# A change to a kernel

A Trainium2 kernel in raw Bass. Each change is traced through the code before it is run; then its result is given, and at the end why.

## The inputs

From the reference program:

~~~python
D_MODEL = 2048
BATCH = 1
SEQ = 256
DEPTH = 1
CHUNK = 64
N_META = 16
Q_BLOCK = 128
N_BRANCH = 2
BRANCH_WIDTH = D_MODEL // 2
HD_A = 128
H_A = BRANCH_WIDTH // HD_A
KV_A = H_A // 2
ROT_A = HD_A // 4
H_IDX = D_MODEL // 128
D_IDX = 64
ROT_IDX = D_IDX // 4
TOPK_MAX = 256
DK_B = 128
H_B = BRANCH_WIDTH // DK_B
DV_B = BRANCH_WIDTH // H_B
ROPE_THETA = 500000.0
EPS = 1e-6
SPLIT_SIZES = (H_A * HD_A, KV_A * HD_A, KV_A * HD_A, BRANCH_WIDTH,
               H_IDX * D_IDX, D_IDX, H_IDX,
               H_B * DK_B, H_B * DK_B, H_B * DV_B, BRANCH_WIDTH,
               N_BRANCH * D_MODEL)
N_IN = sum(SPLIT_SIZES)
GRID_W = 64
HEAD_DIM = 128
N_Q_HEADS = 8
N_KV_HEADS = 2
Q_PER_KV = N_Q_HEADS // N_KV_HEADS
ATTN_W = N_Q_HEADS * HEAD_DIM
KV_W = N_KV_HEADS * HEAD_DIM
ROPE_THETA_2 = 10000.0
HYENA_W = D_MODEL - ATTN_W
HYENA_GROUPS = 8
HYENA_ORDER = 2
SHORT_TAPS = 3
FILTER_EMB = 33
FILTER_HIDDEN = 64
DECAY_TARGET = 1e-2
FAST_DECAY_PCT = 0.3
def setup_inputs(seed=0):
    out = dict(first_inputs(seed))
    for name, value in second_inputs(seed + 1).items():
        if name != "x":
            out[name + "_2"] = value
    return out
def setup_inputs(seed=0):
    import zlib
    import numpy as np
    out = dict(_drawn_inputs(seed))
    spreads = {}
    factors = {'hgrn_lb_logits': 8.0,
     'norm_g': 3.246,
     'q_norm_g': 8.0,
     'k_norm_g': 8.0,
     'idx_k_norm_g': 5.973,
     'hgrn_out_norm_g': 17.35,
     'b_gate_2': 64.0,
     'hy_conv_b_2': 52.792,
     'flt_b1_2': 64.0,
     'flt_b2_2': 64.0,
     'flt_b3_2': 64.0,
     'flt_freq_2': 64.0,
     'q_norm_g_2': 37.091,
     'k_norm_g_2': 28.661,
     'mix_norm_g_2': 2.901,
     'flt_w1_2': 8.0,
     'flt_w2_2': 8.0,
     'flt_w3_2': 8.0,
     'flt_w4_2': 8.0,
     'ffn_norm_g_2': 8.0}
    for name, (base, spread) in spreads.items():
        noise = np.random.default_rng([zlib.crc32(name.encode()), seed]).standard_normal(out[name].shape)
        drawn = base * np.exp(spread * noise) if base else spread * noise
        out[name] = __import__('jax').numpy.asarray(drawn.astype(out[name].dtype))
    for name, factor in factors.items():
        out[name] = (out[name] * factor).astype(out[name].dtype)
    return out
~~~

## The kernel

This version passes the check below. Parts that the changes do not touch are left out, as marked.

~~~python
import math
from contextlib import ExitStack
import numpy as np
import concourse.bass as bass
from concourse import mybir
F32 = mybir.dt.float32
F32R = mybir.dt.float32r
I32 = mybir.dt.int32
ALU = mybir.AluOpType
ACT = mybir.ActivationFunctionType
AX_X = mybir.AxisListType.X
P = 128
D = 2048
T = 256
NT = T // P
META = 16
TM = META + T
KEYS = ((0, 72), (72, 72), (144, 128))
KT = D // P
W = 512
EPS = 1e-6
BW = D // 2
BKT = BW // P
HA, KVA, HD = 8, 4, 128
HI, DI = 16, 64
TOPK = 64
CHUNK = 64
ROT_A, ROT_I = HD // 4, DI // 4
THETA_1, THETA_2 = 500000.0, 10000.0
HB = 8
N_FIRST, N_STAGES, N_CONSTS, N_LATER = 2, 19, 7, 5
LEVELS = 7
C_QA, C_KA, C_VA, C_ZA, C_QI, C_KI = 0, 1024, 1536, 2048, 3072, 4096
C_WI, C_QB, C_FB, C_IB, C_ZB, C_GATES = 4160, 4176, 5200, 6224, 7248, 8272
HQ2, HKV2 = 8, 2
U_W = 3 * BW
PROJ2_W = U_W + BW + 2 * HKV2 * HD
FEATS, HID = 33, 64
D_FF = 5632
FKT = D_FF // P
GRID_W = 64
NEG, TAKEN, BIG = -2.0e38, -3.0e38, 1.0e30
ROUND = 12582912.0
PI_1 = 3.140625
PI_2 = float((np.array([math.pi - PI_1], np.float32).view(np.uint32) & np.uint32(0xFFFFF000)).view(np.float32)[0])
PI_3 = float(np.float32(math.pi - PI_1 - PI_2))
def hybrid_layers(nc, a, out):
    ctx = ExitStack()
    with ctx:
        base = 4224
        spot = [base]
        def at(name, shape, dt, offset):
            return nc.alloc_sbuf_tensor_at(name, shape, dt, offset=offset)
        def place(name, shape, dt=F32):
            t = at(name, shape, dt, spot[0])
            spot[0] += -(-4 * int(np.prod(shape[1:])) // 32) * 32
            return t
# ... lines 58 to 66 stand in the diff
        vec_a = place("vec_a", [P, 96])
        vec_b = place("vec_b", [P, 74])
        vec_c = place("vec_c", [P, 37])
        g_q = place("g_q", [P, HD])
        g_k = place("g_k", [P, HD])
        g_i = place("g_i", [P, DI])
        g_o = place("g_o", [P, HD])
        g_q2 = place("g_q2", [P, HD])
# ... lines 75 to 81 stand in the diff
        ones = place("ones", [P, 1])
        ms = place("ms", [P, 16])
        rt = place("rt", [P, 16])
        rs = place("rs", [P, 16])
        nw = place("nw", [P, 16])
        rx = place("rx", [P, 4])
        sm = place("sm", [P, 3, 4])
        lb = place("lb", [P, 3, HB])
        feat_sum = place("feat_sum", [P, P])
        w1_hi = place("w1_hi", [P, FEATS + 1], F32R)
# ... lines 92 to 97 stand in the diff
        rope_q = place("rope_q", [P, NT, 4, ROT_A // 2])
        rope_k = place("rope_k", [P, NT, 4, ROT_A // 2])
# ... lines 100 to 110 stand in the diff
        hf_lo = at("hf_lo", [P, KT - 2, T], F32R, f_at + 18 * KB + LINE)
        assert f_at + 32 * KB + LINE <= x1_at
        hm_hi = at("hm_hi", [P, KT, T], F32R, f_at + 64)
        hm_lo = at("hm_lo", [P, KT, T], F32R, f_at + 64 + 16 * KB)
        y_hi = at("y_hi", [P, 2, BKT, T], F32R, y0 + 64)
        y_lo = at("y_lo", [P, 2, BKT, T], F32R, y0 + 16 * KB + 64)
        kw_raw = at("kw_raw", [P, KT, DI + HI], F32, y0)
        kw_hi = at("kw_hi", [P, KT, DI + HI], F32R, y0 + 5 * KB)
# ... lines 119 to 125 stand in the diff
        stage_a = at("stage_a", [96, P], F32, d0 + 40 * KB)
        stage_b = at("stage_b", [74, P], F32, d0 + 41 * KB)
        stage_c = at("stage_c", [37, P], F32, d0 + 42 * KB)
        z = at("z", [P, NT, D], F32, d0)
        sq = at("sq", [P, W], F32, x1_at + 13 * KB)
        v = at("v", [P, len(KEYS), KVA * HD], F32, d0 + 16 * KB)
        fbt = at("fbt", [P, HB, TM], F32, d0 + 21 * KB + 512)
        ib = at("ib", [P, NT, BW], F32, d0 + 30 * KB)
        ibm = at("ibm", [META, BW], F32, d0 + 38 * KB)
        FM_SLOTS = 3
        ibt = at("ibt", [P, FM_SLOTS, TM], F32, d0 + 42 * KB)
# ... lines 137 to 165 stand in the diff
        hq = at("hq", [P, 4, T], F32, g0 + 3 * 4352)
        ql = at("ql", [P, 4, T], F32, g0 + 3 * 4352 + 4096)
        kl = at("kl", [P, 4, T], F32, g0 + 3 * 4352 + 2 * 4096)
        attn = at("attn", [P, NT, 4, P], F32, g0 + 3 * 4352 + 3 * 4096)
        state = at("state", [P, 4, P], F32, g0 + 3 * 4352 + 4 * 4096)
        klm = at("klm", [P, 4, META], F32, g0 + 3 * 4352 + 4 * 4096 + 2048)
        kd = at("kd", [P, 4, P], F32, d0 + 16 * KB)
        kdm = at("kdm", [META, 4, P], F32, d0 + 18 * KB)
        merged = at("merged", [P, NT, D], F32, d0 + 22 * KB)
        sg = at("sg", [P, 2, NT, W], F32, d0 + 38 * KB)
        sg_early = at("sg_early", [P, 2, 2, NT, W], F32, x1_at)
        mt = at("mt", [P, NT, W], F32, d0 + 46 * KB)
        junk2 = at("junk2", [P, D], F32, h_at)
        x1t_hi0 = at("x1t_hi0", [P, 4, T], F32R, d0 - LINE)
        x1t_lo0 = at("x1t_lo0", [P, 4, T], F32R, d0 + 4 * KB - LINE + 64)
        x1t = at("x1t", [P, 3, 2, 4, T], F32R, d0 + 8 * KB)
        filt = at("filt", [P, 2, 4, W], F32, d0 + 60 * KB)
        f_arg = at("f_arg", [P, P], F32, d0)
        f_n = at("f_n", [P, P], F32, d0 + 512)
        f_m = at("f_m", [P, P], F32, d0 + 1024)
        f_r = at("f_r", [P, P], F32, d0 + 1536)
        f_h = at("f_h", [P, P], F32, d0 + 2048)
        f_w2 = at("f_w2", [P, P], F32, d0 + 2560)
        f_w3 = at("f_w3", [P, P], F32, d0 + 3072)
        f_w4 = at("f_w4", [P, 2 * BW], F32, d0 + 4 * KB)
        decay = at("decay", [P, NT, BW], F32, d0 + 12 * KB)
# ... lines 192 to 201 stand in the diff
        uq = at("uq", [P, 2, NT, W], F32, h_at + 8 * KB)
        zt = at("zt", [P, NT, BW], F32, h_at + 8 * KB)
        sq2 = at("sq2", [P, W], F32, h_at + 16 * KB)
        u = at("u", [P, 2, 2, T], F32, d0 + 32 * KB)
        dgm = at("dgm", [P, T], F32, d0 + 46 * KB)
        onesm = at("onesm", [P, P], F32, d0 + 47 * KB)
        ukv = at("ukv", [P, NT, W], F32, d0 + 40 * KB)
        kt2 = at("kt2", [P, HKV2, T], F32, d0 + 44 * KB)
        p2 = at("p2", [P, 2, 2, T], F32, d0 + 46 * KB)
        pt2 = at("pt2", [P, 2, 2, NT, P], F32, d0 + 50 * KB)
        spec = at("spec", [P, 4, W], F32, d0 + 48 * KB)
# ... lines 213 to 219 stand in the diff
        mt2 = at("mt2", [P, 4, T], F32, h_at + 16 * KB)
        hid = at("hid", [P, FKT, T], F32, d0)
        hid_junk = at("hid_junk", [P, D], F32, d0)
        st_hi = at("st_hi", [P, 2, 4, T], F32R, d0 + 44 * KB + 64)
        st_lo = at("st_lo", [P, 2, 4, T], F32R, d0 + 52 * KB + 64)
        gact = at("gact", [P, 4, T], F32, d0 + 60 * KB + LINE)
        hact = at("hact", [P, 4, T], F32, d0 + 64 * KB + LINE)
        dg2 = at("dg2", [P, T], F32, d0 + 68 * KB + LINE)
        onesq2 = at("onesq2", [P, P], F32, d0 + 70 * KB)
        zf = at("zf", [P, 3, 3, P], F32, x1_at)
        prod = at("prod", [P, 3, P], F32, x1_at + 4608)
        rest = at("rest", [P, 3, P], F32, x1_at + 6144)
        part = at("part", [P, 3, P], F32, x1_at + 7680)
        names = ["total", "shift", "lost", "lost2"]
        gp = {n: at(n, [P, P], F32, x1_at + 9216 + 512 * i) for i, n in enumerate(names)}
        ps = [ctx.enter_context(nc.psum_tensor(f"ps{i}", [P, W], F32)) for i in range(8)]
        def sem(name):
            return ctx.enter_context(nc.semaphore(name))
        consts_in = sem("consts_in")
        later_in = sem("later_in")
        stages_in = sem("stages_in")
        squared = sem("squared")
        rs_ready = sem("rs_ready")
        turn_lo = sem("turn_lo")
        turn_hi = sem("turn_hi")
        turn_done = sem("turn_done")
        kw_stage = sem("kw_stage")
        kw_in = sem("kw_in")
        first_in = sem("first_in")
        x_in = [sem(f"x_in{c}") for c in range(4)]
        meta_in = sem("meta_in")
        meta_stage = sem("meta_stage")
        raw_first = sem("raw_first")
        first_hi = sem("first_hi")
        first_lo = sem("first_lo")
        warm_ready = sem("warm_ready")
        raw_in = [sem(f"raw_in{s}") for s in range(4)]
        split_hi = sem("split_hi")
        split_lo = sem("split_lo")
        half_done = sem("half_done")
        chunk_kept = sem("chunk_kept")
# ... lines 261 to 276 left out
        act_step = sem("act_step")
# ... lines 278 to 322 left out
        hb_prod = sem("hb_prod")
# ... lines 324 to 398 left out
        CHUNKS2 = [U_W, U_W + W, U_W + BW] + [W * i for i in U_ORDER]
# ... lines 400 to 430 left out
        H_BANK = [2 + k % 6 for k in range(KT)]
        IDX_AT = QI_AT[1] + 7
        IDX_UNITS = [(0, list(range(e + 6 * u, min(e + 6 * u + 6, HI), 2))) for u in range(3) for e in range(2)] \
            + [(1, [h]) for h in range(HI)]
# ... lines 435 to 455 left out
        assert HG_AT[0] >= ZB_AT + 4 and TOP_AT[1] + 8 < ATT_AT + 2 * HA and HG_END[1] + 10 <= 8 * Q_P1
# ... lines 457 to 507 left out
        def half_blocks(x, lev, which=1):
# ... lines 509 to 517 left out
        def _(sp):
# ... lines 519 to 545 left out
            sp.dma_start(kw_raw[:, :, :], tile_rows(w_in, 0, D, slice(C_KI, C_KI + DI + HI))).then_inc(kw_in, 16)
            def load_halves(q, w, c0):
                for s in range(4):
                    sp.wait_ge(split_lo, 8 * q + 2 * s - 6)
                    sp.dma_start(raw[:, s, :, :].rearrange("p k (e n) -> p (k e) n", e=2),
                                 tile_rows(w, (s % 2) * BW, BW, slice(c0 + (s // 2) * T, c0 + (s // 2) * T + T))
# ... lines 552 to 568 left out
            def load_branches2(j):
                for s in range(4):
# ... lines 571 to 573 left out
                    sp.dma_start(raw[:, s, :, :].rearrange("p k (e n) -> p (k e) n", e=2),
                                 tile_rows(w, 0, BW, slice(c0, c0 + T))).then_inc(raw_in[s], 16)
# ... lines 576 to 590 left out
            with sp.Fori(0, D_FF // W) as j:
                for i, w in enumerate((a["w_ffn_gate_2"][0], a["w_ffn_up_2"][0])):
                    for s in range(4):
                        sp.wait_ge(split_lo, 8 * (Q_FFN + i + 2 * j) + 2 * s - 6)
                        sp.dma_start(raw[:, s, :, :].rearrange("p k (e n) -> p (k e) n", e=2),
                                     tile_rows(w, (s // 2) * BW, BW, bass.ds(j * W + (s % 2) * T, T))
# ... lines 597 to 600 left out
            for s in range(4):
                q = Q_DOWN + FKT // 4 - 1
                sp.wait_ge(split_lo, 8 * q + 2 * s - 6)
                sp.dma_start(raw[:, s, :, :].rearrange("p (k e) n -> p k (e n)", e=2),
                             tile_rows(a["w_ffn_down_2"][0], D_FF - 4 * P + (s % 2) * 2 * P, 2 * P,
                                       slice((s // 2) * BW, (s // 2) * BW + BW))).then_inc(raw_in[s], 16)
# ... lines 607 to 613 left out
        def _(pool):
# ... lines 615 to 635 left out
            const_loads = [
                (rope_a[:, :, :, :], a["c_rope_a"][META:TM].rearrange("(b p) c n -> p b c n", p=P)),
                (rope_am[:, :, :], a["c_rope_a"][0:META]),
                (rope_i[:, 0:NT, :, :], a["c_rope_i"][META:TM].rearrange("(b p) c n -> p b c n", p=P)),
                (rope_i[:, NT, :, :], a["c_rope_i"][0:P]),
                (g_q[:, :], a["q_norm_g"].broadcast_to([P, HD])),
                (g_k[:, :], a["k_norm_g"].broadcast_to([P, HD])),
                (g_i[:, :], a["idx_k_norm_g"].broadcast_to([P, DI])),
# ... lines 644 to 651 left out
            assert len(later_loads) == N_LATER
            assert len(const_loads) == N_CONSTS and len(stage_loads) == N_STAGES
# ... lines 654 to 710 left out
            for table, name in ((t_cos, "c_cos"), (t_sin, "c_sin"), (i_cos, "c_icos"), (i_sin, "c_isin")):
# ... lines 712 to 715 left out
        def _(act):
# ... lines 717 to 738 left out
            def keep_h_hi(k):
                act.wait_ge(h_turned, k + 1)
                act.activation(h_hi[:, k, META:TM], ps[H_BANK[k]][:, 0:T], ACT.Copy, scale=vec_a[:, k:k + 1]
# ... lines 742 to 782 left out
            def keep_chunk(n):
# ... lines 784 to 790 left out
                elif c0 < C_KI:
                    dst = [qi[:, b, c0 - C_QI:c0 - C_QI + W] for b in range(NT)]
                elif c0 < C_FB:
                    dst = [qb[:, b, c0 - C_QB:c0 - C_QB + W] for b in range(NT)]
                elif c0 < C_GATES:
                    dst = [z[:, b, BW + c0 - C_ZB:BW + c0 - C_ZB + W] for b in range(NT)]
# ... lines 797 to 828 left out
            def squares(heads):
                act.wait_ge(rs_ready, n_roots[0])
                for i, (p, src, col) in enumerate(heads):
                    ins = act.activation(sqj[0:p, :], src, ACT.Square, accum_out=ms[0:p, col:col + 1])
# ... lines 833 to 852 left out
            def attention_step(g):
# ... lines 854 to 889 left out
                if r == 0 and 0 <= i < NT * HA:
# ... lines 891 to 894 left out
                    ins = keep_bank(pt[0:72, i % 2, 0:2, :].rearrange("p k n -> p (k n)"), bank, 72)
                    if i >= HA:
                        ins = keep_bank(pt[:, i % 2, 2, :], bank, P, c0=2 * P)
                    ins.then_inc(pt_kept, 1)
                for b in range(NT):
                    if g == ZA_AT + 2 * b:
# ... lines 901 to 904 left out
                        act.activation(silu_a[:, :], z[:, b, 0:BW], ACT.Sigmoid).then_inc(za_sig, 1)
                    if g == ZB_AT + 2 * b:
# ... lines 907 to 910 left out
                        act.activation(silu_a[:, :], z[:, b, BW:D], ACT.Sigmoid).then_inc(zb_sig, 1)
            def hgrn_step(g, half):
# ... lines 913 to 934 left out
                for c in range(NT):
                    if e == 7 + 2 * c:
                        act.wait_ge(hb_kept, 2 * half + c + 1)
                        squares([(P, qb[:, c, (4 * half + i) * HD:(4 * half + i + 1) * HD], 4 * c + i) for i in range(4)])
# ... lines 939 to 943 left out
            def branch_step(g):
                if 2 <= g < KT // 2:
                    for k in (2 * g, 2 * g + 1):
                        keep_h_hi(k)
                if g == META_AT + 2:
                    act.wait_ge(meta_stage, 2)
                    act.activation(h_hi[:, :, 0:META], mg[:, :, :], ACT.Copy).then_inc(meta_stage, 1)
                if g == KW_AT - 2:
                    act.wait_ge(kw_in, 16)
                    act.activation(kw_hi[:, :, :], kw_raw[:, :, :], ACT.Copy).then_inc(kw_stage, 1)
                if g == KW_AT + 3:
                    act.wait_ge(kw_stage, 3)
                    act.activation(kwt[:, :], ps[2][0:DI + HI, 0:TM], ACT.Copy).then_inc(kw_stage, 1)
# ... lines 957 to 969 left out
                if g == KWT_AT + 2:
                    act.wait_ge(kw_stage, 5)
                    for i in range(3):
                        p = META if i == 2 else P
                        ins = act.activation(kiw[0:p, i, :], ps[5][0:p, i * (DI + HI):(i + 1) * (DI + HI)],
# ... lines 975 to 1043 left out
            def attention2_step(g):
# ... lines 1045 to 1064 left out
                if r == 0 and 0 <= i < 8:
                    b, h = i // 4, 2 * (i % 4)
                    act.wait_ge(o_prod, base_i + i + 1)
                    act.activation(ya_hi[:, h:h + 2, b * P:(b + 1) * P],
# ... lines 1069 to 1089 left out
            def hyena_step(g):
# ... lines 1091 to 1109 left out
                if 0 <= w < 4:
                    act.wait_ge(z_turned, 4)
                    for i in (2 * w, 2 * w + 1):
                        act.activation(ut[:, 2 * BKT + i, :], ut[:, 2 * BKT + i, :], ACT.Copy,
                                       scale=vec_a[:, 64 + i:65 + i]).then_inc(z_biased, 1)
                for i in range(4):
                    if g == ZS_AT[i] + 2:
# ... lines 1117 to 1119 left out
                        act.activation(even[:, :], ps[ZS_BANK[i][0]][:, :], ACT.Copy).then_inc(z_even, 1)
# ... lines 1121 to 1189 left out
        def _(dve):
# ... lines 1191 to 1240 left out
            dve.tensor_copy(vec_a[:, 0:KT], ps[1][:, 0:KT]).then_inc(vec_kept, 1)
            dve.wait_ge(vec_kept, 1)
            def keep_h_lo(k):
                dve.wait_ge(h_hi_kept, k + 1)
                dve.scalar_tensor_tensor(h_lo[:, k, META:TM], ps[H_BANK[k]][:, 0:T], vec_a[:, k:k + 1],
                                         h_hi[:, k, META:TM].bitcast(F32), ALU.mult, ALU.subtract).then_inc(h_lo_kept, 1)
# ... lines 1247 to 1280 left out
            qi_h = qi[:, :, :].rearrange("p b (h d) -> p b h d", d=DI)
# ... lines 1282 to 1299 left out
            def norm_step(g):
                if g == KI_AT:
                    dve.wait_ge(kw_stage, 6)
                    head_norm(kiw[:, :, 0:DI], P, NT + 1, DI, g_i)
                if g == KI_AT + 1:
                    half = ROT_I // 2
                    tmp = [sq[:, i * 3 * half:(i + 1) * 3 * half].rearrange("p (g d) -> p g d", d=half)
                           for i in range(4)]
                    rotate(kiw[:, :, 0:half], kiw[:, :, half:2 * half], rope_i[:, :, 0, :], rope_i[:, :, 1, :], tmp)
                if g == KI_AT + 2:
                    for i in range(2):
                        dve.tensor_copy(ki2[:, :, i, :], kiw[:, :, 0:DI])
                    dve.tensor_scalar(wi[:, :, :], kiw[:, 0:NT, DI:DI + HI], HI ** -0.5 * DI ** -0.5, None,
                                      ALU.mult).then_inc(ki_ready, 1)
                    dve.wait_ge(ki_ready, 1)
                if g == KIT_AT + 2:
                    dve.wait_ge(ki_turned, 1)
                    dve.tensor_copy(kit[:, :], ps[2][:, 0:TM]).then_inc(ki_kept, 1)
                for i in range(2):
                    for b in range(NT):
                        if g == QI_AT[i] + b:
                            dve.wait_ge(chunk_kept, kept_by(CHUNK_OF[C_QI + i * W]))
                            rotate_heads(qi_h[:, b, 8 * i:8 * i + 8, :], P, 8, ROT_I // 2, rope_i[:, b],
                                         (qi_ready, NT * i + b + 1))
                    if g == QI_AT[i] + 5:
                        dve.wait_ge(qi_turned, i + 1)
                        for p in range(2):
                            x = 4 * i + 2 * p
                            ins = dve.tensor_copy(qit[:, x:x + 2, :].rearrange("p h t -> p (h t)"), ps[6 + p][:, :])
# ... lines 1329 to 1348 left out
            def select_step(g):
                u = g - IDX_AT - 2
                if 0 <= u < len(IDX_UNITS):
# ... lines 1352 to 1354 left out
                    for x, h in enumerate(heads):
                        src = relu[:, u % 2, x * nk:(x + 1) * nk]
                        added = unit_heads_before(u) + x
                        if added % HI == 0:
                            ins = dve.tensor_scalar(score[:, b, 0:nk], src, wi[:, b, h:h + 1], None, ALU.mult)
                        else:
                            dve.wait_ge(idx_acc, added)
                            ins = dve.scalar_tensor_tensor(score[:, b, 0:nk], src, wi[:, b, h:h + 1],
                                                           score[:, b, 0:nk], ALU.mult, ALU.add)
                        ins.then_inc(idx_acc, 1)
                for b in range(NT):
# ... lines 1366 to 1369 left out
                    if slot == 0:
                        dve.wait_ge(idx_acc, HI * (b + 1))
# ... lines 1372 to 1380 left out
            def softmax_step(g):
# ... lines 1382 to 1404 left out
                for b in range(NT):
                    if g == ZA_AT + 2 * b:
                        dve.wait_ge(za_sig, 2 * b + 1)
                        dve.tensor_tensor(z[:, b, 0:BW], z[:, b, 0:BW], silu_a[:, :], ALU.mult).then_inc(za_sig, 1)
                    if g == OA_AT + b:
                        dve.wait_ge(za_sig, 4)
                        dve.wait_ge(o_kept, NT * HA)
                        dve.tensor_tensor(z[:, b, 0:BW], z[:, b, 0:BW], oa[:, b, :], ALU.mult).then_inc(ya_ready, 1)
                    if g == ZB_AT + 2 * b:
                        dve.wait_ge(zb_sig, 2 * b + 1)
                        dve.tensor_tensor(z[:, b, BW:D], z[:, b, BW:D], silu_a[:, :], ALU.mult).then_inc(zb_sig, 1)
                    if g == ZB_AT + 2 * b + 1:
                        dve.wait_ge(zb_sig, 2 * b + 2)
                        dve.wait_ge(later_in, 16 * N_LATER)
                        zb_h = z[:, b, BW:D].rearrange("p (h d) -> p h d", d=HD)
                        link(dve.tensor_tensor(zb_h, zb_h, g_o[:, :].unsqueeze(1).broadcast_to([P, HB, HD]), ALU.mult))
            def hgrn_step(g, half):
# ... lines 1422 to 1500 left out
                for c in range(NT):
                    if e == 6 + 2 * c:
                        dve.wait_ge(hb_prod, 2 * half + c + 1)
                        dve.tensor_copy(qb[:, c, half * W:half * W + W], ps[6 + c][:, :]).then_inc(hb_kept, 1)
                if e == 9:
                    dve.wait_ge(squared, (3 + half + 1) * NT)
                    rstd(P, 8, HD)
                    for c in range(NT):
                        for i in range(4):
                            cols = slice((h0 + i) * HD, (h0 + i + 1) * HD)
                            zz = z[:, c, BW + (h0 + i) * HD:BW + (h0 + i + 1) * HD]
                            ins = dve.scalar_tensor_tensor(zz, qb[:, c, cols], rs[:, 4 * c + i:4 * c + i + 1], zz,
                                                           ALU.mult, ALU.mult)
                    ins.then_inc(y_ready, 1)
            def branch_step(g):
                if 2 <= g < KT // 2:
                    for k in (2 * g, 2 * g + 1):
                        keep_h_lo(k)
                if g == META_AT + 2:
                    dve.wait_ge(meta_stage, 1)
                    dve.tensor_tensor(mg[:, :, :], ps[2][:, 0:KT * META].rearrange("p (k t) -> p k t", t=META),
                                      vec_a[:, 0:KT].unsqueeze(2).broadcast_to([P, KT, META]),
                                      ALU.mult).then_inc(meta_stage, 1)
                if g == META_AT + 3:
                    dve.wait_ge(meta_stage, 3)
                    dve.tensor_tensor(h_lo[:, :, 0:META], mg[:, :, :], h_hi[:, :, 0:META].bitcast(F32),
                                      ALU.subtract).then_inc(meta_stage, 1)
                if g == KW_AT - 2:
                    dve.wait_ge(kw_stage, 1)
                    dve.tensor_tensor(kw_lo[:, :, :], kw_raw[:, :, :], kw_hi[:, :, :].bitcast(F32),
                                      ALU.subtract).then_inc(kw_stage, 1)
                if g == VEC_AT + 2:
                    for i, (bank, c0, dst, first, n) in enumerate(((6, 0, vec_a, KT, 96), (7, 0, vec_b, 0, 74),
# ... lines 1534 to 1650 left out
            def filter_step(g):
# ... lines 1652 to 1707 left out
                if g == SPEC_AT + 1:
                    dve.wait_ge(f_norm, 1)
                    dve.reciprocal(inv_norm[:, :], ps[2][:, 0:BKT]).then_inc(inv_kept, 1)
# ... lines 1711 to 1761 left out
            def attention2_step(g):
# ... lines 1763 to 1783 left out
                if r == 0 and 0 <= i < 8:
                    b, h = i // 4, 2 * (i % 4)
                    dve.wait_ge(ya_hi_kept, i + 1)
                    dve.tensor_tensor(ya_lo[:, h:h + 2, b * P:(b + 1) * P],
                                      ps[ATT2_BANK[i % 3]][:, 0:2 * P].rearrange("p (h t) -> p h t", t=P),
                                      ya_hi[:, h:h + 2, b * P:(b + 1) * P].bitcast(F32),
# ... lines 1790 to 1806 left out
            def hyena_step(g):
# ... lines 1808 to 1837 left out
                if g == Z_AT:
                    dve.wait_ge(u_conv, 16)
                    dve.tensor_tensor(ut[:, 2 * BKT:, :], ut[:, 2 * BKT:, :], ut[:, BKT:2 * BKT, :],
                                      ALU.mult).then_inc(z_ready, 1)
                for i in range(4):
                    if g == ZX_AT[i]:
# ... lines 1844 to 1846 left out
                        dve.tensor_tensor(zx[:, part, 0, :], even[:, :], odd, ALU.add)
                        a_, b_ = ((odd, even[:, :]), (even[:, :], odd))[1 - part]
# ... lines 1849 to 1876 left out
                for r in range(4):
                    if g == YH_AT[r] + 4:
# ... lines 1879 to 1884 left out
                        for x in range(2):
                            i = 2 * r + x
                            cols = slice(x * T, (x + 1) * T)
                            dve.scalar_tensor_tensor(tmp[:, cols].rearrange("p (n s) -> p s n", s=2),
                                                     ps[6 + r % 2][:, cols].rearrange("p (s n) -> p s n", s=2),
                                                     inv_norm[:, i:i + 1],
                                                     ut[:, 2 * BKT + i, :].rearrange("p (n s) -> p s n", s=2),
# ... lines 1892 to 2030 left out
        def _(pe):
            def product(dst, left, w_h, w_l, first, last):
                hi, lo = left
                pe.matmul(dst, hi, w_h, start=first, stop=False)
                pe.matmul(dst, hi, w_l, start=False, stop=False)
                return pe.matmul(dst, lo, w_h, start=False, stop=last)
# ... lines 2037 to 2072 left out
                                for b in range(NT):
                                    c = (2 * w + x) * P
                                    ins = pe.transpose(ps[bank][:, x * T + b * P:x * T + (b + 1) * P],
                                                       src[:, b, c:c + P], ident[:, :])
                            ins.then_inc(turn_done, 1)
            def turned(e, h):
                pe.wait_ge(turn_lo, 8 * e + h + 1)
            def x1_tile(k, i):
                cols = slice(i * P, (i + 1) * P)
                return x1t_row(k, cols)
            def chunk(q, halves, left, dsts, width=W, step=None, new=None, fresh=False):
                n = 2 * len(halves)
                for x, h in enumerate(halves):
                    if new is not None:
                        turned(new, h)
                    if fresh:
                        pe.wait_ge(y_lo_kept, max(h + 1, 2))
                    first_step = isinstance(q, int) and q == 0 and h == 0
                    if isinstance(q, int) and q == 0 and h:
                        pe.wait_ge(h_lo_kept, 2 * h + 2)
                    if first_step:
                        for e in range(2):
                            pe.wait_ge(h_lo_kept, e + 1)
                            pe.wait_ge((first_lo, split_lo)[e], 1)
                            for i, dst in enumerate(dsts):
                                ins = product(dst, left(e, i), w_hi[:, 0, e, 0:width], w_lo[:, 0, e, 0:width],
                                              e == 0, False)
                    else:
                        pe.wait_ge(split_hi, 8 * q + h + 1)
                        for e in range(2):
                            k = 2 * x + e
                            for i, dst in enumerate(dsts):
                                by_high(dst, left(k, i), w_hi[:, h % 4, e, 0:width], k == 0)
                        pe.wait_ge(split_lo, 8 * q + h + 1)
                        for e in range(2):
                            k = 2 * x + e
                            for i, dst in enumerate(dsts):
                                ins = pe.matmul(dst, left(k, i)[0], w_lo[:, h % 4, e, 0:width],
                                                start=False, stop=(k == n - 1))
                    ins.then_inc(half_done, 1)
                    if step is not None:
                        step(8 * q + h)
# ... lines 2115 to 2121 stand in the diff
                    f = 2 * FM.index(q) + half
                    if h % 4 == 0:
                        if q in (CHUNK_OF[C_KA], CHUNK_OF[C_FB]):
                            pe.wait_ge(chunk_kept, kept_by(q - 2 + half))
                        if f >= 2:
                            pe.wait_ge(fm_kept, 2 * f - 2)
                    by_tile(q, h, 4 * (h % 4), h_moving, [ps[3 * half + x][:, 0:TM] for x in range(2)], KT - 1)
                    step(8 * q + h)
                    turn_step(8 * q + h)
            def turn_units(g):
                for n in FM_BACK:
                    c0 = CHUNKS[n][0]
                    for u in range(4):
                        if g == 8 * n + 3 + 4 * (u // 2) + FM_TURN + 2 * (u % 2):
                            t = fm_turn(n, u)
                            pe.wait_ge(fm_kept, fm_unit(n, u) + 1)
                            pe.wait_ge(ki_kept, 1)
                            if t:
                                pe.wait_ge(fm_back, t)
                            if c0 == C_IB and u == 0:
                                pe.wait_ge(o_kept, NT * HA)
                            src = (ibt if c0 >= C_IB else kvt)[:, t % FM_SLOTS, :]
                            if c0 == C_VA:
                                for b, (k, n_k) in enumerate(KEYS):
                                    ins = pe.transpose(ps[2][0:n_k, b * P:(b + 1) * P], src[:, k:k + n_k], ident[:, :])
                                ins.then_inc(fm_turned, 1)
                                continue
                            pe.transpose(ps[2][0:META, 0:P], src[:, 0:META], ident[:, :])
                            for b in range(NT):
                                ins = pe.transpose(ps[2][:, (b + 1) * P:(b + 2) * P],
                                                   src[:, META + b * P:META + (b + 1) * P], ident[:, :])
                            ins.then_inc(fm_turned, 1)
            def h_tile(k, i):
                cols = slice(0, META) if i == 2 else slice(META + i * P, META + (i + 1) * P)
                return h_hi[:, k, cols], h_lo[:, k, cols]
            def merged_tile(k, i):
                cols = slice(i * P, (i + 1) * P)
                return hm_hi[:, k, cols], hm_lo[:, k, cols]
            def warm(n, cols=W):
                for _ in range(n):
                    pe.matmul(ps[0][:, 0:cols], junk[:, 0:P], junk[:, 0:cols], start=True, stop=True)
            def turn_h(k):
# ... lines 2164 to 2174 left out
            pe.transpose(ps[1][:, 0:KT], stage_a[0:KT, :], ident[0:KT, 0:KT]).then_inc(vec_turned, 1)
# ... lines 2176 to 2180 left out
            def attention_step(g):
# ... lines 2182 to 2189 left out
                for x in range(2):
                    if g == QI_AT[x] + 2:
                        pe.wait_ge(qi_ready, NT * x + NT)
                        pe.wait_ge(qi_kept, 1) if x else pe.wait_ge(rsb_kept, 1)
                        for i in range(4):
                            for b in range(NT):
                                c = (i % 2) * T + b * P
                                ins = pe.transpose(ps[6 + i // 2][:, c:c + P],
                                                   qi[:, b, (4 * x + i) * P:(4 * x + i + 1) * P], ident[:, :])
                        ins.then_inc(qi_turned, 1)
                u = g - IDX_AT
                if 0 <= u < len(IDX_UNITS) and u % 2 == 0:
# ... lines 2202 to 2208 left out
                    for x in range(len(heads)):
                        for e in range(2):
                            h = IDX_UNITS[u + e][1][x]
                            rows = slice(e * DI, e * DI + DI)
                            ins = pe.matmul(ps[6 + e][:, x * nk:(x + 1) * nk], qit[rows, h // 2, b * P:(b + 1) * P],
                                            kit[rows, 0:nk], start=True, stop=True)
# ... lines 2215 to 2243 left out
                if r == 0 and 0 <= i < NT * HA:
# ... lines 2245 to 2248 left out
                    for k, (_k0, n_k) in enumerate(KEYS[0:2 + b]):
                        ins = pe.matmul(dst, pt[0:n_k, i % 2, k, :], v[0:n_k, k, cols], start=(k == 0), stop=(k == 1 + b))
# ... lines 2251 to 2270 left out
            def hgrn_step(g, half):
# ... lines 2272 to 2275 left out
                if e == 4:
# ... lines 2277 to 2281 left out
                    for i in range(2):
                        for x in range(2):
                            for b in range(NT):
                                h = h0 + 2 * i + x
                                ins = pe.transpose(ps[6 + i][:, x * T + b * P:x * T + (b + 1) * P],
                                                   qb[:, b, h * HD:(h + 1) * HD], ident[:, :])
# ... lines 2288 to 2329 left out
                    ins.then_inc(st_prod, 1)
                for c in range(NT):
                    if e == 4 + 2 * c:
                        pe.wait_ge(st_kept, 2 * half + c + 1)
                        for i in range(4):
                            dst = ps[6 + c][:, i * P:(i + 1) * P]
                            pe.matmul(dst, attn[:, c, i, :], ib[:, c, vals[i]], start=True, stop=False)
                            ins = pe.matmul(dst, ql[:, i, c * P:(c + 1) * P], state[:, i, :], start=False, stop=True)
                        ins.then_inc(hb_prod, 1)
            def y_step(g):
                for i, (at_slot, bank) in enumerate(YT):
                    if g == at_slot:
                        if i < 4:
                            pe.wait_ge(ya_ready, NT)
                        else:
                            pe.wait_ge(y_ready, 2)
                        if i in (2, 3):
                            pe.wait_ge(hb_kept, 4)
                        if i in (4, 5):
                            pe.wait_ge(chunk_kept, N_PROJ)
                        if i > 5:
                            pe.wait_ge(y_lo_kept, i - 1)
                        for e in range(2):
                            k = 2 * (i % 4) + e
                            for b in range(NT):
                                c = (i // 4) * BW + k * P
                                ins = pe.transpose(ps[bank][:, e * T + b * P:e * T + (b + 1) * P], z[:, b, c:c + P],
                                                   ident[:, :])
                        ins.then_inc(y_turned, 1)
            def branch_step(g):
                y_step(g)
                if g < KT // 2 - 2:
                    for k in (2 * g + 4, 2 * g + 5):
                        turn_h(k)
                if g == META_AT:
                    pe.wait_ge(meta_in, 16)
                    pe.wait_ge(h_lo_kept, KT - 3)
                    for k in range(KT):
                        ins = pe.transpose(ps[2][:, k * META:(k + 1) * META], xm[:, k * P:(k + 1) * P],
                                           ident[0:META, 0:META])
                    ins.then_inc(meta_stage, 1)
                if g == KW_AT:
# ... lines 2372 to 2379 stand in the diff
                    pe.wait_ge(vec_kept, 4)
                    n = DI + HI
                    for i in range(3):
                        cols = slice(0, META) if i == 2 else slice(META + i * P, META + (i + 1) * P)
                        ins = pe.transpose(ps[5][0:META if i == 2 else P, i * n:(i + 1) * n], kwt[:, cols],
                                           ident[0:n, 0:n])
                    ins.then_inc(kw_stage, 1)
                if g == VEC_AT:
                    pe.wait_ge(stages_in, 16 * N_STAGES)
                    for bank, c0, src, n in ((6, 0, stage_a, 96), (7, 0, stage_b, 74), (7, P, stage_c, 37), (7, 2 * P, stage_g, 32)):
                        pe.transpose(ps[bank][:, c0:c0 + n], src[0:n, :], ident[0:n, 0:n]).then_inc(vec_turned, 1)
                if g == RSB_AT:
                    pe.wait_ge(dg_ready, 1)
                    pe.wait_ge(vec_kept, 4)
                    pe.matmul(ps[7][:, 0:TM], onesq[:, :], dg[:, :], start=True, stop=True).then_inc(rsb_prod, 1)
                attention_step(g)
                turn_units(g)
                for half in range(2):
                    hgrn_step(g, half)
            for n, (c0, width, m) in enumerate(CHUNKS):
                if m:
                    chunk_fm(n, branch_step)
                    continue
                if n - 2 in FM:
                    pe.wait_ge(fm_kept, fm_unit(max(x for x in FM if x < n), 1 + 2 * (n % 2)) + 1)
                elif n >= 2:
                    pe.wait_ge(chunk_kept, kept_by(n - 2))
                bank = 3 * (n % 2)
                chunk(n, range(8), h_tile, [ps[bank + b][:, 0:width] for b in range(NT)], width, branch_step)
            def filter_step(g):
                for i, w in ((1, f_w2), (2, f_w3)):
                    if g == SIN_AT[i - 1] + 1:
                        pe.wait_ge(fw_in, 16 * 4)
                        pe.wait_ge(f_h_ready, i)
                        pe.matmul(ps[3 * i - 3][:, 0:P], w[:, :], f_h[:, :], start=True, stop=True).then_inc(f_prod, 1)
                for c in range(2):
                    if g == TAPS_AT[c]:
                        pe.wait_ge(f_h_ready, 3)
                        pe.wait_ge(late_in, 16 * 4)
                        pe.wait_ge(br_kept, 4)
                        if c:
                            pe.wait_ge(f_banks, 1)
# ... lines 2422 to 2427 left out
                if g == SPEC_AT - 1:
# ... lines 2429 to 2431 left out
                    for i in range(BKT):
# ... lines 2433 to 2436 left out
                if r == 0 and 0 <= i < 4:
# ... lines 2438 to 2442 left out
                    for b in range(NT):
                        left = (t_cos, t_sin)[part][:, b, :]
# ... lines 2445 to 2524 left out
            def hyena_step(g):
# ... lines 2526 to 2529 left out
                if 0 <= w < 4:
# ... lines 2531 to 2534 left out
                    for x in range(4):
                        i = 4 * (w % 2) + x
                        src = ut[:, 2 * BKT + i, :].rearrange("p (n s) -> p s n", s=2)[:, b, :]
                        ins = pe.transpose(ps[ZT_BANK[w]][:, x * P:(x + 1) * P], src, ident[:, :])
                    ins.then_inc(z_turned, 1)
                for i in range(4):
                    if g == ZS_AT[i]:
# ... lines 2542 to 2545 left out
                        for b in range(NT):
                            ins = pe.matmul(ps[ZS_BANK[i][b]][:, :], (t_cos, t_sin)[part][:, b, :],
# ... lines 2548 to 2573 left out
            def ya_moving(k):
                return ya_hi[:, k, :], ya_lo[:, k, :]
            def gate2(q):
                c = GATE_QUAD.index(q)
                for h in range(8):
# ... lines 2579 to 2584 left out
                    chunk_wide(q, h, 4 * (h % 4), x1_moving, (3 * (1 - half), 3 * (1 - half) + 1), KT - 1, branch2_step)
            def branches2(q):
                j = P_QUAD.index(q)
                pe.wait_ge(yh_lo_kept, 4)
                for h in range(8):
# ... lines 2590 to 2592 left out
                    chunk_wide(q, h, 4 * (h % 2), (yh_moving, ya_moving)[i], ((2, 5), (6, 7))[half], BKT - 1)
            def chunk_u(n, step):
                q, m = Q_PROJ2 + n, n - 3
                for h in range(8):
# ... lines 2597 to 2602 left out
                    by_tile(q, h, 4 * (h % 4), x1_moving, [ps[3 * (1 - half) + x][:, 0:T] for x in range(2)], KT - 1)
# ... lines 2604 to 2626 left out
            def chunk_ff(q, banks, new=None, step=None):
                for h in range(8):
                    if new is not None:
                        turned(new, 2 * (2 * (h // 4) + h % 2) + 1)
                    by_tile(q, h, 8 * (h // 4) + 4 * (h % 2), ht_moving,
                            [ps[banks[2 * (h // 2 % 2) + x]][:, 0:T] for x in range(2)], KT - 1)
# ... lines 2633 to 2664 left out
            def down_last(k, par):
                pe.wait_ge(hs_lo, k + 1)
                for h in range(8):
                    s = 2 * (h // 2 % 2) + h % 2
                    outs = [(4 * b + 2 * (h // 4) + e, e, slice(b * P, (b + 1) * P)) for e in range(2) for b in range(NT)]
                    if h == 7:
                        pe.wait_ge(split_lo, 8 * (Q_DOWN + k) + h + 1)
                        for bank, e, cols in outs:
                            product(ps[bank][:, :], (st_hi[:, par, s, cols], st_lo[:, par, s, cols]),
# ... lines 2674 to 2690 left out
def constants():
# ... lines 2692 to 2697 left out
    c = {"c_ident": np.eye(P, dtype=f), "c_rope_a": rope(ROT_A), "c_rope_i": rope(ROT_I)}
# ... lines 2699 to 2712 left out
    at = np.arange(T, dtype=f)
# ... lines 2714 to 2726 left out
    deltas = np.abs(np.linspace(math.log(1e-2) / 1.5, math.log(1e-2) / 0.3, BW, dtype=f))
# ... lines 2728 to 2753 left out
~~~

## The check

Each version is built for the chip and then run in the instruction-level simulator with its race detector on. The run must end, and the outputs must be finite and agree with the reference within bounds. A version can fail by a data race, a semaphore race, a deadlock, NaN or inf, wrong values, a read of memory that it has not written, or a refusal by the build. The simulator fills memory that was never written with NaN and refuses most reads of bytes that still belong to an earlier tile.

## Change 1, to the kernel above

~~~diff
--- before.py
+++ after.py
@@ -58,9 +58,12 @@
         raw = place("raw", [P, 4, 4, W])
         w_hi = place("w_hi", [P, 4, 2, W], F32R)
         w_lo = place("w_lo", [P, 4, 2, W], F32R)
+        LINE, PHASE, HROW = 256, 64, 320
+        spot[0] += (PHASE - spot[0]) % LINE
         h_at = spot[0]
-        h_hi = place("h_hi", [P, KT, TM], F32R)
-        h_lo = place("h_lo", [P, KT, TM], F32R)
+        h_hi = at("h_hi", [P, KT, HROW], F32R, h_at)
+        h_lo = at("h_lo", [P, KT, HROW], F32R, h_at + 4 * KT * HROW)
+        spot[0] += 4 * (2 * KT * HROW - HROW + TM)
         x1_at = spot[0]
         x1 = place("x1", [P, NT, D])
         ident = place("ident", [P, P])
@@ -75,7 +78,7 @@
         g_k2 = place("g_k2", [P, HD])
         rope_a = place("rope_a", [P, NT, 2, ROT_A // 2])
         rope_am = place("rope_am", [META, 2, ROT_A // 2])
-        rope_i = place("rope_i", [P, NT + 1, 2, ROT_I // 2])
+        rope_i = at("rope_i", [P, NT + 1, 2, ROT_I // 2], F32, h_at + 4 * TM)
         rope_2 = place("rope_2", [P, NT, 2, 2, 32])
         masks_at = spot[0]
         masks = place("masks", [P, LEVELS + 1, P], I32)
@@ -92,6 +95,7 @@
         w1_lo = place("w1_lo", [P, FEATS])
         inv_norm = place("inv_norm", [P, BKT])
         top8 = place("top8", [P, 8])
+        stage_g_at = spot[0]
         stage_g = place("stage_g", [P, P])
         vec_g = place("vec_g", [P, 32])
         rsb = place("rsb", [P, TM])
@@ -100,11 +104,10 @@
         rope_km = place("rope_km", [META, 4, ROT_A // 2])
         rsq = place("rsq", [P, 2, NT, 4])
         gcol = place("gcol", [P, 1])
-        LINE, PHASE = 256, 64
         d0 = spot[0] + (PHASE - spot[0]) % LINE + LINE
         KB = 1024
-        y0 = d0 + 56 * KB
-        assert y0 + 34 * KB <= nc.sbuf_usable_end, (y0 + 34 * KB, nc.sbuf_usable_end)
+        y0 = d0 + 53 * KB + 512
+        assert y0 + 32 * KB + 64 <= nc.sbuf_usable_end, (y0 + 32 * KB, nc.sbuf_usable_end)
         f_at = h_at + (PHASE - h_at) % LINE
         hf_hi = at("hf_hi", [P, KT, T], F32R, f_at)
         hf_lo01 = at("hf_lo01", [P, 2, T], F32R, f_at + 16 * KB + 64)
@@ -119,7 +122,7 @@
         kw_lo = at("kw_lo", [P, KT, DI + HI], F32R, y0 + 10 * KB)
         mg = at("mg", [P, KT, META], F32, y0 + 20 * KB)
         kwt = at("kwt", [DI + HI, TM], F32, y0 + 15 * KB)
-        sqj = at("sqj", [P, P], F32, y0 + 31 * KB + 512)
+        sqj = at("sqj", [P, P], F32, stage_g_at)
         xt = at("xt", [P, NT, D], F32, d0)
         xm = at("xm", [META, D], F32, d0 + 16 * KB)
         junk = at("junk", [P, D], F32, d0 + 32 * KB)
@@ -137,29 +140,29 @@
         kvt = at("kvt", [P, FM_SLOTS, TM], F32, d0 + 34 * KB)
         dg = at("dg", [P, TM], F32, d0 + 31 * KB)
         onesq = at("onesq", [P, P], F32, d0 + 33 * KB)
-        qb = at("qb", [P, NT, BW], F32, d0 + 46 * KB)
+        qb = at("qb", [P, NT, BW], F32, d0 + 45 * KB + 512)
         qa = at("qa", [P, NT, HA * HD], F32, d0 + 22 * KB)
         oa = at("oa", [P, NT, HA * HD], F32, d0 + 22 * KB)
         ka = at("ka", [P, NT, KVA * HD], F32, d0 + 38 * KB)
         kam = at("kam", [META, KVA * HD], F32, d0 + 54 * KB)
-        qi = at("qi", [P, NT, HI * DI], F32, d0 + 46 * KB)
+        qi = at("qi", [P, NT, HI * DI], F32, d0 + 45 * KB + 512)
         k0 = d0 + 43 * KB
         kiw = at("kiw", [P, NT + 1, DI + HI], F32, k0)
         ki2 = at("ki2", [P, NT + 1, 2, DI], F32, k0 + 960)
-        a0 = y0
+        a0 = d0 + 56 * KB
         qt = at("qt", [P, HA, T], F32, a0)
         kt = at("kt", [P, KVA, TM], F32, a0 + 8 * KB)
-        qit = at("qit", [P, HI // 2, T], F32, a0 + 14 * KB)
-        kit = at("kit", [P, TM], F32, a0 + 22 * KB)
-        wi = at("wi", [P, NT, HI], F32, a0 + 24 * KB + 512)
-        s0 = a0 + 24 * KB + 640
+        qit = at("qit", [P, HI // 2, T], F32, a0 + 12 * KB + 512)
+        kit = at("kit", [P, TM], F32, a0 + 20 * KB + 512)
+        wi = at("wi", [P, NT, HI], F32, a0 + 21 * KB + 768)
+        s0 = a0 + 22 * KB
         score = at("score", [P, NT, TM], F32, s0)
         relu = at("relu", [P, 2, 2 * TM], F32, s0 + 2176)
         logit = at("logit", [P, 2, TM], F32, s0 + 2176)
-        silu_a = at("silu_a", [P, BW], F32, a0 + 18 * KB)
+        silu_a = at("silu_a", [P, BW], F32, a0 + 16 * KB + 512)
         prob = at("prob", [P, 2, TM], F32, s0 + 2 * 2176)
-        pt = at("pt", [P, 2, 3, P], F32, a0 + 14 * KB)
-        g0 = a0
+        pt = at("pt", [P, 2, 3, P], F32, a0 + 12 * KB + 512)
+        g0 = d0 + 54 * KB
         forget = at("forget", [P, 4, TM], F32, g0)
         back = at("back", [P, 4, TM], F32, g0 + 4352)
         hkey = at("hkey", [P, 4, TM], F32, g0 + 2 * 4352)
@@ -192,10 +195,10 @@
         taps = at("taps", [P, 2, NT, BW], F32, d0 + 20 * KB)
         absd = at("absd", [P, 2, NT, BW], F32, d0 + 36 * KB)
         t_cos = at("t_cos", [P, 2, P], F32, d0 + 76 * KB)
-        t_sin = at("t_sin", [P, 2, P], F32, d0 + 78 * KB)
+        t_sin = at("t_sin", [P, 2, P], F32, h_at + 38 * KB)
         i_cos = at("i_cos", [P, 2, P], F32, d0 + 56 * KB)
         i_sin = at("i_sin", [P, 2, P], F32, d0 + 58 * KB)
-        even = at("even", [P, W], F32, d0 + 88 * KB)
+        even = at("even", [P, W], F32, h_at + 36 * KB)
         zx = at("zx", [P, 2, 2, W], F32, d0 + 40 * KB)
         ut = at("ut", [P, 3 * BKT, T], F32, h_at)
         qt2 = at("qt2", [P, HQ2, T], F32, h_at)
@@ -213,7 +216,7 @@
         sg2 = at("sg2", [P, 2, 2, NT, W], F32, d0 + 32 * KB)
         ft = at("ft", [P, 2, W], F32, masks_at)
         rope_q2 = at("rope_q2", [P, NT, 2, 4, 32], F32, masks_at)
-        ya_hi = at("ya_hi", [P, BKT, T], F32R, d0 + 80 * KB)
+        ya_hi = at("ya_hi", [P, BKT, T], F32R, d0 + 77 * KB)
         ya_lo = at("ya_lo", [P, BKT, T], F32R, f_at + 24 * KB)
         yh = at("yh", [P, 2, 2, BKT // 2, T], F32R, d0 + 60 * KB)
         merged2 = at("merged2", [P, KT, T], F32, h_at)
@@ -2115,7 +2118,7 @@
                     if isinstance(q, int):
                         turn_step(8 * q + h)
             def h_moving(k):
-                return h_hi[:, k, :], h_lo[:, k, :]
+                return h_hi[:, k, 0:TM], h_lo[:, k, 0:TM]
             def chunk_fm(q, step):
                 for h in range(8):
                     half = h // 4
@@ -2372,8 +2375,8 @@
                     pe.wait_ge(kw_stage, 2)
                     pe.wait_ge(meta_stage, 4)
                     for k in range(KT):
-                        ins = product(ps[2][0:DI + HI, 0:TM], (kw_hi[:, k, :], kw_lo[:, k, :]), h_hi[:, k, :],
-                                      h_lo[:, k, :], k == 0, k == KT - 1)
+                        ins = product(ps[2][0:DI + HI, 0:TM], (kw_hi[:, k, :], kw_lo[:, k, :]), h_hi[:, k, 0:TM],
+                                      h_lo[:, k, 0:TM], k == 0, k == KT - 1)
                     ins.then_inc(kw_stage, 1)
                 if g == KWT_AT:
                     pe.wait_ge(kw_stage, 4)
~~~

### Trace

1. Hunks in order.
 - Alignment before `h_at`; `h_hi`/`h_lo` rows widened from 272 to `HROW` = 320 words, `x1_at` shifted.
 - `rope_i` into a row tail of `h_hi`.
 - `stage_g_at` recorded; `y0` from d0+56 KB to d0+53.5 KB, new assert; `sqj` onto `stage_g`.
 - `qb`, `qi` down 512 B; `a0` = d0+56 KB, `g0` = d0+54 KB; `qit`, `kit`, `wi`, `s0`, `silu_a`, `pt` repacked.
 - `t_sin`, `even` into the h region; `ya_hi` to d0+77 KB.
 - Reads `h_hi[:, k, :]` become `0:TM` in `h_moving` and in the KW product.
 No semaphore or bank changes.

2. Byte total. `raw` + `w_hi` + `w_lo` = 65536, so spot = 4224+65536 = 69760, which is 128 mod 256; adding 192 gives `h_at` = 69952 (64 mod 256). The h advance is 4*(10240-320+272) = 40768, so `x1_at` = 110720. After `x1`, `ident`, vectors and gains: 131296; `rope_a`, `rope_am`: 131680; `rope_2`: 132704 = `masks_at`; masks: 136800; the small tiles through `top8`: 138176 = `stage_g_at`; through `gcol`: 141280. `d0` = 141280+96+256 = 141632. `y0` = 196416, and y0+32 KB+64 = 229248. Is that below `nc.sbuf_usable_end`? The physical partition is 224 KiB = 229376, so 128 B remain. The same sum for the earlier layout gives d0 = 135744 and an asserted end of 227904, so the limit is at least 227904, and the Trainium skill's 208 KiB figure is not the limit here. Its exact value between 227904 and 229376 is not printed. This stays a small risk of a build refusal.

3. Other ends. `klm` ends at g0+31744 = 228672. `prob` and `relu` end at s0+6528 = 228032. `ya_hi` ends at d0+85 KB = 228672. `y_lo` ends exactly at the asserted 229248. All fit under it.

4. h rows. `h_lo` starts at h_at+20480; row 15 starts at +39680 and its 272 words end at +40768 = `x1_at`. The declared tail overlaps `x1` by 192 B, but the accesses stop at TM: `h_hi[:, k, META:TM]`, `h_lo[:, :, 0:META]`, `h_tile`, and now `0:TM`. The matmul width stays 272, matching `ps[2][0:DI + HI, 0:TM]`. No unwritten padding is read.

5. `rope_i` has 3*2*8*4 = 192 B at h_at+1088..1280, exactly the tail of row 0. Could something overlay it while live? `ut`, `hm_hi`, `junk2`, `qt2`, `hf_hi` and `merged2` cover it, but all belong to later phases, while the printed readers are `rotate` at KI_AT + 1 and `rotate_heads` at QI_AT, when h itself must still be intact. The constant load writes it under its own name. Closed.

6. `sqj` on `stage_g` (512 B each). Could a square overwrite `stage_g` before its transpose at VEC_AT? PE waits `stages_in, 16 * N_STAGES`, then transposes. At KWT_AT PE waits `vec_kept, 4`, which needs VEC_AT's copies beyond the first one. Matmuls complete in order (the Trainium skill, TensorE page), so ACT's `kw_stage, 5` for `kiw` orders that square behind the transpose. Whether some hidden `squares` call comes sooner is in omitted lines. The printed hgrn call is far later.

7. d-region neighbours. `ki2` ends at 44032+960+1536 = 46528 and `qi`/`qb` start at 46592. `ibt` ends at 43008+3264 = 46272. `qb` ends at 53.5 KB = y0. `kam` (54..56 KB) now lies on `kw_raw`. DVE's last read of `kw_raw` is at KW_AT-2, and `kam` belongs to the K chunk, which `chunk_fm` holds to `kept_by(q - 2 + half)`, so its slot is at least chunk 2. `sg` now shares 45.5..46 KB with `qb`. The assert keeps HG_END[1]+10 at or before 8*Q_P1. `sg` itself already lay on `ib` and `ibt`.

8. a-region, relative to a0: `qt` 0..8192, `kt` 8192..12544, `qit` 12800..20992, `kit` 20992..22080, `wi` 22272..22400, `score` from 22528. No overlap. `pt` ends at 15872, before `silu_a` at 16896, which ends at 20992 where `kit` starts. The old pairings are kept.

9. a against kw tiles, y0-relative: `qt` 2560..10752, `kt` to 15104, `kwt` 15360..16448, `qit` from 15360. `kwt` is not hit by `qt` or `kt`. `qt` heads 2..7 touch `kw_hi`, and head 7 touches `kw_lo`; previously heads 5..7 touched `kw_hi`. Could an early head land before the KW product ends? The writer of `qt` is fed by PE transposes; any issued after KW_AT are ordered by in-order completion. Their slots are in omitted lines, so nothing printed shows a failure.

10. g against y. `g0` is y0+512. `y_hi` pairs at y0+64.. step 2048 meet forget, back, hkey and hq in the same sets as before; `y_lo` pairs meet hq/ql, ql, ql/kl, kl, kl/attn, attn, attn/state and state/klm, again identical sets. Existing ordering therefore covers the same producer and consumer pairs. `hq` (13568..17664) now touches `kt`'s tail, but `forget` and `back` already required `qt` to be dead, and `ZB_AT + 4` bounds `silu_a`.

11. `t_sin` at h_at+38..39 KB and `even` at +36..38 KB. Live beside them: `ut` 0..24 KB, `ya_lo` f_at+24..32 KB with f_at = h_at, and `hm_lo` to 32832 B. All end below 36864. `h_lo` rows 14 and 15 held these bytes. The `t_cos` and `t_sin` loads fill tiles that lay in `y_lo` (`t_cos` still does), so their wait must cover the branch products, the last of which follow the h chunks. The wait itself is left out. `t_cos` 76..77 KB, `ya_hi` 77..85 KB and `yh` 60..76 KB are disjoint.

12. Weighing. No certain fault appears. The riskiest new accesses are the `t_sin` load over `h_lo` and the `sqj` write over `stage_g`; the second is closed by PE order plus `kw_stage, 5`, while the first leans on the omitted table-load wait. The sizes abut exactly, with 128 B left to the physical end. The forecast is a pass, with residual risk of a data race or the space assert.

Verdict before the run: it passes the check (chance of passing: 76 in 100).

### Result

The version passed the check. It also gave the right result on a Trainium2 chip.

## Why change 1 passed

A near version failed with a data race:

~~~text
RaceCondition: Single-core race (core 0)
READ(state_146) without proper synchronization with prior op WRITE(sqj_103) which is Activation instruction #349, but this READ is only synchronized with Activation instructions through #342.
Prior Instruction I-2435 : ACT Activation wait:S[act_step]>=25 out=[dt.float32@sqj_103_set:[[128, 128], [1, 128]], dt.float32@ms_71_set+3:[[16, 128], [1, 1]]] in=[dt.float32@qb_120_set+384:[[2048, 128], [1, 128]], 0, 1, 0] func=ActivationFunctionType.Square  update:S[squared]++1
[cut]
~~~

From that version to this one (the hunks that bear on the fault; 4 others are left out):

~~~diff
--- before.py
+++ after.py
@@ -96,4 +96,5 @@
         inv_norm = place("inv_norm", [P, BKT])
         top8 = place("top8", [P, 8])
+        stage_g_at = spot[0]
         stage_g = place("stage_g", [P, P])
         vec_g = place("vec_g", [P, 32])
@@ -106,5 +107,5 @@
         d0 = spot[0] + (PHASE - spot[0]) % LINE + LINE
         KB = 1024
-        y0 = d0 + 53 * KB
+        y0 = d0 + 53 * KB + 512
         assert y0 + 32 * KB + 64 <= nc.sbuf_usable_end, (y0 + 32 * KB, nc.sbuf_usable_end)
         f_at = h_at + (PHASE - h_at) % LINE
@@ -122,5 +123,5 @@
         mg = at("mg", [P, KT, META], F32, y0 + 20 * KB)
         kwt = at("kwt", [DI + HI, TM], F32, y0 + 15 * KB)
-        sqj = at("sqj", [P, P], F32, y0 + 31 * KB + 512)
+        sqj = at("sqj", [P, P], F32, stage_g_at)
         xt = at("xt", [P, NT, D], F32, d0)
         xm = at("xm", [META, D], F32, d0 + 16 * KB)
~~~

The delicate spot is where ACT dumps its throwaway squares. `squares` writes `sqj` when `hgrn_step` normalises a head, for c = 0 while `state` is still in use.

In the near version, `y0 = d0 + 53 * KB` and `sqj` at `y0 + 31 * KB + 512` give d0+86528..87040. With `g0 = d0 + 54 * KB`, as printed here and absent from the near diff, `state` is d0+84736..86784 and `klm` is d0+86784..87040. The scratch therefore covers the last 256 B of `state` and all of `klm`.

The message fits. Its writer is the Square of `qb` +384 into `ms` +3, which is c = 0, i = 3 of the first half. The instruction that reads `state` is cut; it is likely the c = 1 product or a later state read. The printed product waits on `st_kept`, not `squared`.

The deciding rule comes from the message: a read must be ordered after an earlier write of the same bytes.

Here `sqj` is at `stage_g_at`, outside the g region. `stage_g` is last read, in printed lines, by the VEC_AT transpose. The move to `y0 = d0 + 53 * KB + 512` alone would also have put the old formula at d0+87040, just past `klm` (not run). In the original kernel `sqj` began at y0+32256, beyond `klm`'s end at y0+31744.

The trace in hindsight. Step 6 decided most: it closed the new home of `sqj` on `stage_g`. It never asked what the old address would hit, so the `state`/`klm` overlap behind the near failure stayed unseen. Step 10 lists what meets `y_lo` without `sqj`, which sat in its last 2048 B piece before.

Step 7, "`sg` itself already lay on `ib`": `ib` is d0+30..38 KB and `sg` starts at 38 KB; it lay on `ibm` and `ibt`.

Step 11, "rows 14 and 15 held these bytes": that fits `t_sin` only; `even` at 36864..38912 covers data of rows 12, 13 and 14.

Steps 6, 7, 9 and 11 rested partly on left-out lines. The pass settles the space assert and, for the simulator, the `t_sin` load; the separate chip run gave the right result.

To carry over. When overlaid buffers are repacked at fixed offsets, compute the scratch output of each `accum_out` activation as a byte range too, and compare it with every tile live in that phase, here among them `state`.
